# A change to a kernel

A Trainium2 kernel in raw Bass. Each change is traced through the code before it is run; then its result is given, and at the end why.

## The inputs

From the reference program:

~~~python
D_MODEL = 2048
BATCH = 1
SEQ = 256
DEPTH = 1
DEC_BATCH = 8
DEC_SEQ = 4
PAST_LEN = 256
PAGE_SIZE = 128
GDN_HEADS = 8
GDN_DK = 128
GDN_DV = 128
GDN_CONV = 4
GDN_CHUNK = 64
GDN_QK_W = GDN_HEADS * GDN_DK
GDN_V_W = GDN_HEADS * GDN_DV
DSA_HEADS = 8
DSA_KV_HEADS = 2
DSA_HEAD_DIM = 128
IDX_HEADS = 8
IDX_DIM = 64
IDX_SCALE = IDX_HEADS ** -0.5 * IDX_DIM ** -0.5
DSA_TOPK = 256
Q_BLOCK = 128
ROPE_THETA = 500000.0
ROPE_FRACTION = 4
D_FF = 5632
FFN_CONV = 3
NORM_EPS = 1e-6
kernel_name = "hybrid_gdn_dsa_convffn_decode_step"
~~~

The reference program's inputs, by name, type and shape:

~~~text
x_prompt: float32 [1, 256, 2048]
x_sample: float32 [8, 4, 2048]
c_prompt: float32 [1, 2048]
c_sample: float32 [8, 2048]
cache_k: float32 [1, 20, 128, 2, 128]
cache_v: float32 [1, 20, 128, 2, 128]
cache_idx_k: float32 [1, 20, 128, 64]
page_table: int32 [8, 2]
state_gdn: float32 [1, 8, 8, 128, 128]
state_gdn_conv: float32 [1, 8, 3, 3072]
state_ffn_conv: float32 [1, 8, 2, 11264]
w_ada: float32 [1, 2048, 12288]
b_ada: float32 [1, 12288]
g_norm1: float32 [1, 2048]
w_in: float32 [1, 2048, 10328]
w_gdn_conv: float32 [1, 4, 3072]
a_log: float32 [1, 8]
dt_bias: float32 [1, 8]
g_gdn_norm: float32 [1, 128]
w_gdn_out: float32 [1, 1024, 2048]
w_dsa_out: float32 [1, 1024, 2048]
w_o: float32 [1, 2048, 2048]
g_norm2: float32 [1, 2048]
w_up: float32 [1, 2048, 11264]
w_ffn_conv: float32 [1, 3, 11264]
b_ffn_conv: float32 [1, 11264]
w_down: float32 [1, 5632, 2048]
g_final: float32 [2048]
~~~

## The kernel

This version passes the check below. Parts that the changes do not touch are left out, as marked.

~~~python
from contextlib import ExitStack
import numpy as np
import concourse.bass as bass
from concourse import mybir
P = 128
D_MODEL, SEQ, DB, TS = 2048, 256, 8, 4
PAGE, PAST, NPOOL = 128, 256, 20
H, DK, CONV = 8, 128, 4
QH, KV, HD = 8, 2, 128
IH, ID = 8, 64
D_FF, FCONV = 5632, 3
ROPE_THETA, EPS = 500000.0, 1e-6
NS = DB * TS
N = SEQ + NS
NC = 1 + DB
NCP = NC + NC % 2
KT = D_MODEL // P
KS, CT = 4, 2
SLOT = KS * CT * P
RAW, RAW_I, RAW_M, RAW_A = 8, 6, 7, 4
RING, RING_I, RING_M, RING_A = 4, 3, 2, 2
QKV_T, Z_T, DSA_T = 3 * H, H, 16
# ... lines 23 to 25 left out
HB = 4
# ... lines 27 to 34 left out
V_BADA = 0
V_G1 = V_BADA + 6 * KT
# ... lines 37 to 42 left out
V_ALL = V_GN + 1
PHASES = [("ada1", 2 * KT // CT * (KT // KS)), ("small", KT // KS), ("dsa", DSA_T // CT * (KT // KS)), ("z", Z_T // CT * (KT // KS)),
          ("qkv", QKV_T // CT * (KT // KS)), ("ada2", 4 * KT // CT * (KT // KS)),
          ("out", (KT // CT) * (2 * (KT // KS) + 2 * (H // KS))), ("wo", KT // CT * (KT // KS)),
          ("ffn", NCH * 2 * FC // CT * (KT // KS) + (NCH - 1) * KT // CT), ("last", KT // CT)]
BASE = {}
_b = 0
for _n, _c in PHASES:
# ... lines 51 to 57 stand in the diff
LO_TILE = (12, 13, 14, 15, 10, 11, 8, 9)
# ... lines 59 to 66 stand in the diff
    n, s = divmod(j, KT // KS)
    if N_DSA <= n < N_Z:
# ... lines 69 to 78 stand in the diff
KIND = [(k, FILL[:j].count(k)) for j, k in enumerate(FILL)]
TB = 2
AK, AS = KS // TB, KT * TB // KS
D_AT = [j for j, (k, _) in enumerate(KIND) if k == "D"]
A_LAST = [j for j, (k, i) in enumerate(KIND) if k == "A" and i % AS == AS - 1]
TURN_AT = {a + 1: g for g, a in enumerate(A_LAST)}
# ... lines 85 to 91 stand in the diff
HALVES = (0, P // 2)
NPAIR, QST = H // 2, 22
NPOS = NPAIR * PST + NTAIL
QUAD_POS = [1 + i * (NPAIR * PST - 2) // (2 * QST) for i in range(2 * QST)]
def fill_gaps():
    w = {"A": 4 * CT * P, "D": 24 * N}
    total, at, gaps = sum(w[k] for k in FILL), 0, [[] for _ in range(NPOS)]
# ... lines 99 to 105 left out
def quad_at(p):
    return divmod(QUAD_POS.index(p), QST) if p in QUAD_POS else None
def mix_slot(j):
    kind, i = KIND[j]
    if kind == "A":
        return BASE["ada2"] + TB * (KT // KS) * (i // AS) + i % AS // TB
# ... lines 112 to 117 stand in the diff
_b = BASE["ffn"]
for _n, (_c, _k) in enumerate(SUPERS):
    BASE[f"up{_n}"] = _b
    _b += _k * 2 * FC // CT * (KT // KS)
    BASE[f"dn{_n}"] = _b
# ... lines 123 to 129 left out
def ffn_slots():
    per, up_of = 4 * (KT // KS) + KT // CT, (0, KT // KS, 2 * (KT // KS) + KT // CT, 3 * (KT // KS) + KT // CT)
    out = []
    for first, count in SUPERS:
# ... lines 134 to 211 left out
def decoder_step(nc, A, O):
    f32, f32r, i32 = mybir.dt.float32, mybir.dt.float32r, mybir.dt.int32
    ALU, ACT, AX = mybir.AluOpType, mybir.ActivationFunctionType, mybir.AxisListType
    ds = bass.ds
    ctx = ExitStack()
    with ctx:
        base0 = ((nc.sbuf_base + 31) // 32) * 32
        class Place:
            def __init__(self, at):
                self.at = at
            def take(self, name, shape, dt=f32):
                size = 4 * int(np.prod(shape[1:]))
                t = nc.alloc_sbuf_tensor_at(name, shape, dt, offset=self.at)
                self.at += (size + 31) // 32 * 32
                return t
# ... lines 227 to 230 left out
        for name, size in CONST_SIZE.items():
# ... lines 232 to 236 left out
        ident, ones = cv["ident"], cv["ones"]
# ... lines 238 to 245 left out
        vec = fixed.take("vec", [P, V_ALL])
        ada = fixed.take("ada", [P, 6 * KT, NC])
        c_f = fixed.take("c_f", [P, KT, NCP])
# ... lines 249 to 251 left out
        h_hi = fixed.take("h_hi", [P, KT, N], f32r)
        h_lo = fixed.take("h_lo", [P, KT, N], f32r)
# ... lines 254 to 265 left out
        raw, rest, w_hi = three(raw_a, raw_b, raw_c), three(rest_a, rest_b, rest_c), three(hi_a, hi_b, hi_c)
        rest_at = fixed.at
# ... lines 268 to 271 left out
        pd = Place(rest_at).take("pd", [P, KT, N])
# ... lines 273 to 276 left out
        cond_2 = (cond_t, cond_u)
        qkv = pl.take("qkv", [P, QKV_T, N])
# ... lines 279 to 333 left out
        tp = Place(tail_at)
# ... lines 335 to 343 left out
        amul = np_.take("amul", [P, KT, NC])
# ... lines 345 to 347 left out
        tt = gp.take("tt", [P, 8, P])
        dec = Place(gp.at).take("dec", [P, 4, P])
        x_p = gp.take("x_p", [P, 4, P])
# ... lines 351 to 367 stand in the diff
        ttc = gq.take("ttc", [P, 8, BL])
        b_c = r_1[:, 0, :].rearrange("p (c n) -> p c n", c=4)
        nv_1 = gq.take("nv_1", [P, 2, P])
        gs = Place(dead_at)
        kv_s = gs.take("kv_s", [P, 2, P])
        kq_b = gq.take("kq_b", [P, 4, DB, 2 * TS])
# ... lines 374 to 390 left out
        NT = 2 * H + 2
# ... lines 392 to 408 left out
        mix = Place(qkv_at + 2 * H * N * 4).take("mix_hi", [P, KT, N], f32r)
# ... lines 410 to 424 left out
        bank = [ctx.enter_context(nc.psum_tensor(f"bank{i}", [P, 512], f32)) for i in range(8)]
        hs_p = bank[2][:, :].rearrange("p (k n) -> p k n", k=KT)
        def sem(name):
            return ctx.enter_context(nc.semaphore(name))
        raw_in = [sem(f"raw_in{i}") for i in range(RAW)]
        raw_free = [sem(f"raw_free{i}") for i in range(RAW)]
        hi_ready = sem("hi_ready")
        lo_ready = sem("lo_ready")
        ring_free = sem("ring_free")
        cond_cp = sem("cond_cp")
        cond_done = sem("cond_done")
        grp_free = [sem(f"grp_free{i}") for i in range(4)]
        c_in = sem("c_in")
        const_in, x_in, out_done = sem("const_in"), sem("x_in"), sem("out_done")
# ... lines 439 to 441 left out
        xr_ready, sq_sum = sem("xr_ready"), sem("sq_sum")
        x_in2 = sem("x_in2")
        h_t, h_hi_ready, h_lo_ready = sem("h_t"), sem("h_hi_ready"), sem("h_lo_ready")
        hs_t, hs_hi, hs_lo = sem("hs_t"), sem("hs_hi"), sem("hs_lo")
        conv_w, conv_y, conv_used, conv_z = sem("conv_w"), sem("conv_y"), sem("conv_used"), sem("conv_z")
        small_done = sem("small_done")
        row_dve, row_act = sem("row_dve"), sem("row_act")
        G = {n: sem("gdn_" + n) for n in (
            "pe rq tr sq ssq ln rowm e dec kend nv t bt xs us s1c r1 o rs root on ot og oh ol spout").split()}
        Q = {n: sem("quad_" + n) for n in "pe kqv e dec nv t bt xs ksc r us o rs root on up og oh ol".split()}
        sin, sout = [sem("quad_sin0"), sem("quad_sin1")], [sem("quad_sout0"), sem("quad_sout1")]
# ... lines 453 to 456 left out
        ada_free, pd_done, mix_part, mix_cast = sem("ada_free"), sem("pd_done"), sem("mix_part"), sem("mix_cast")
        X = {n: sem("dsa_" + n) for n in (
            "load raw rot rotd v l8 iwt iwd sw idx rel acc iqm sidx srel ssc newk ikl kvl vt vtd clr qm "
            "s m p pn pt ptm pts o on ot end outd").split()}
        g_sig, mix_done = sem("g_sig"), sem("mix_done")
        x_done = sem("x_done")
# ... lines 463 to 472 stand in the diff
                used[s_] += (groups - s_ + sets - 1) // sets
# ... lines 474 to 485 stand in the diff
            if name == "go":
                j, per_j = 2 * g + 1, 2 * per
            elif name == f"dn{len(SUPERS) - 1}":
                j, per_j = last_down(g, SUPERS[-1][1] - 1), 0
            elif name[:2] == "dn":
                k = SUPERS[int(name[2])][1]
                j, per_j = k * g + k - 1, k * per
            else:
                j, per_j = 4 * g + 3, 4 * per
# ... lines 495 to 509 stand in the diff
            return 3 if (name, j) == ("go", 1) else 1
        def raw_of(name, r):
            return raw_m[r] if name == "mix" else raw[r]
        def rest_in(name, r):
            return rest_m[r] if name == "mix" else rest[r]
        def wait_fill(eng, j):
            r, use = raw_at("mix", j)
            eng.wait_ge(raw_free[r], use + 2)
# ... lines 518 to 525 left out
        def _(sp):
            def load(r, use, slot):
                sp.wait_ge(raw_free[r], use + 1)
                sp.dma_start(raw[r].rearrange("p k c -> p (k c)"),
                             A["stream"][ds(slot, 1), :, :].rearrange("s p n -> (s p) n")).then_inc(raw_in[r], 16)
            def load_one(r, use, at, ring=raw):
                sp.wait_ge(raw_free[r], use + 1)
                sp.dma_start(ring[r].rearrange("p k c -> p (k c)"), A["stream"][at, :, :]).then_inc(raw_in[r], 16)
            def load_rows(r, use, at, k):
                sp.wait_ge(raw_free[r], use + 1)
                sp.dma_start(raw_m[r].rearrange("p (g k) c -> p g (k c)", g=TB),
                             A["stream"][ds(at, TB, step=KT // KS), :, k * AK * CT * P:(k + 1) * AK * CT * P].rearrange("s p n -> p s n")).then_inc(raw_in[r], 16)
# ... lines 538 to 540 left out
            def gather_ik(k):
                b, g, pid = page_of(k)
                u = ID * (b % 2)
                sp.dma_start(ik_c[u:u + ID, b // 2, PAGE * g:PAGE * (g + 1)],
                              A["cik"][ds(pid, 1), :, :].rearrange("s p n -> (s p) n")).then_inc(X["ikl"], 16)
            def gather_kv(k):
                b, g, pid = page_of(k)
                sp.dma_start(kt_c[:, b, :, PAGE * g:PAGE * (g + 1)],
                              A["ck"][ds(pid, 1), :, :].rearrange("s p (k n) -> (s p) k n", k=KV)).then_inc(X["kvl"], 16)
                sp.dma_start(v_c[:, b, g, :],
# ... lines 551 to 565 stand in the diff
                        if j == RAW_I - 1:
                            sp.dma_start(consts[:, CONST_1:], A["consts"][:, CONST_1:]).then_inc(const_in, 16)
                        if j == RAW_I:
                            sp.wait_ge(X["load"], 16)
                        if 0 <= j - RAW_I < 8:
                            gather_ik(2 * (j - RAW_I))
# ... lines 572 to 575 left out
                if n == 2:
                    after = {GAPS[QUAD_POS[s * QST + 6 + hq]][0]: (s, hq) for s in range(2) for hq in range(4)}
                    for j in range(NFILL):
                        if j - RAW_M in after:
                            s, hq = after[j - RAW_M]
                            sp.wait_ge(Q["pe"], q_pe(s, "kss", hq))
                            sp.dma_start(st[:, hq % 2, :, :].rearrange("p b n -> p (b n)"),
# ... lines 583 to 589 stand in the diff
                            load_rows(r, use, mix_slot(j), KIND[j][1] % TB)
                        else:
                            load_one(r, use, mix_slot(j), raw_m)
                    continue
                if n == 3:
                    for j in range(BASE["ffn"] - BASE["go"]):
                        r, use = raw_at("go", j)
                        if j == 5:
                            last = max(k for k in range(NFILL) if raw_at("mix", k)[0] == 6)
                            sp.wait_ge(raw_free[6], raw_at("mix", last)[1] + 2)
                            sp.wait_ge(G["pe"], g_pe(NPAIR - 1, "s2"))
# ... lines 601 to 608 left out
            for j, at in enumerate(ffn_slots()):
                r, use = raw_at("ffn", j)
                load_one(r, use, at)
            for part, (k0, k1) in enumerate(((0, 5), (5, 10), (10, 14), (14, KT))):
                sp.wait_ge(y_ready, k1)
                sp.dma_start(O["y"][:, k0 * N:k1 * N], x[:, k0:k1, :].rearrange("p k n -> p (k n)")).then_inc(out_done, 16)
            sp.wait_ge(out_done, 16 * (7 + 4))
            sp.wait_ge(G["spout"], 16 * NPAIR)
            for m in range(2):
                sp.wait_ge(sout[m], 16 * H // 2)
        @block.gpsimd
        def _(pool):
            for r in range(RAW):
                pool.sem_inc(raw_free[r], 1)
            pool.sem_inc(ring_free, RING)
            pool.sem_inc(sq_used, 2)
            pool.sem_inc(h_lo_ready, HB)
            def lo(name, j, i=0, per=0):
                r, _ = raw_at(name, j, i, per)
                q, cnt = split_at(name, j, i, per)
                pool.wait_ge(hi_ready, cnt + 1)
                nc.gpsimd.tensor_tensor(rest_in(name, r), raw_of(name, r), w_hi[q].bitcast(f32), ALU.subtract).then_inc(lo_ready, 1)
            def run(name, first, count, per):
# ... lines 632 to 637 stand in the diff
                PS = nc.gpsimd.tensor_scalar
                PS(out, sums, 1.0 / DK, EPS, ALU.mult, ALU.add)
                pool.drain()
                nc.gpsimd.tensor_tensor(out, out, cv["nhalf"].to_broadcast(out.shape), ALU.pow).then_inc(done, 1)
# ... lines 642 to 659 left out
        def _(act):
# ... lines 661 to 669 left out
            def hi(name, j, i=0, per=0):
                r, use = raw_at(name, j, i, per)
                q, cnt = split_at(name, j, i, per)
                act.wait_ge(raw_in[r], use * 16 + 16)
                act.wait_ge(ring_free, cnt + freed(name, j))
                if (name, j) == ("go", 3):
                    last = max(k for k in range(NFILL) if raw_at("mix", k)[0] == 5)
                    act.wait_ge(raw_free[5], raw_at("mix", last)[1] + 2)
                A_(w_hi[q], raw_of(name, r), ACT.Copy).then_inc(hi_ready, 1)
# ... lines 679 to 686 left out
            def rms(n):
                act.wait_ge(ssq_ready, n + 1)
                A_(bank[7][:, 0:N], bank[7][:, 0:N], ACT.Ln, bias=eps_c, scale=1.0 / D_MODEL)
                act.drain()
                A_(bank[7][:, 0:N], bank[7][:, 0:N], ACT.Exp, scale=-0.5).then_inc(rs_ready, 1)
            def square_quad(q):
                act.wait_ge(x_in if q < 2 else x_in2, 16)
                A_(sq1[:, 4 * q:4 * q + 4, :], x[:, 4 * q:4 * q + 4, :], ACT.Square).then_inc(sq_ready, 1)
            def round_pair(m):
                act.wait_ge(h_t, m + 1)
                act.wait_ge(xr_ready, m // 2 + 1)
                act.wait_ge(h_lo_ready, 2 * m + 2)
                for k in (2 * m, 2 * m + 1):
                    A_(h_hi[:, k, 0:SEQ], x[:, k, 0:SEQ], ACT.Identity, scale=amul[:, k, 0:1], bias=ada[:, k, 0:1])
                    last = A_(hf[:, k % HB, :], x[:, k, 0:SEQ], ACT.Identity, scale=amul[:, k, 0:1], bias=ada[:, k, 0:1])
                last.then_inc(h_hi_ready, 2)
            def round_samples(b):
                act.wait_ge(hs_t, b + 1)
                A_(h_hi[:, 4 * b:4 * b + 4, SEQ:], hs[:, 4 * b:4 * b + 4, :], ACT.Copy).then_inc(hs_hi, 1)
            def tiles_round():
                for k in range(KT):
                    if k in (0, 4):
                        act.wait_ge(hs_t, 5 + k // 4)
                        ks = slice(0, 4) if k == 0 else slice(4, KT)
                        A_(h_hi[:, ks, SEQ:], hs_p[:, ks, :], ACT.Copy).then_inc(hs_hi, 1)
                    act.wait_ge(h_t, KT // CT + k + 1)
                    A_(h_hi[:, k, 0:SEQ], bank[4 + k % 3][:, 0:SEQ], ACT.Identity,
# ... lines 714 to 733 stand in the diff
                elif j == 4 * N_IN:
                    hi("mix", 0)
            def state_load(s, hq):
# ... lines 737 to 740 left out
            def quad_tiles(s):
                for m, t in enumerate((H, 0)):
                    A_(kq_b[:, :, :, TS * m:TS * (m + 1)], qkv[:, t + 4 * s:t + 4 * s + 4, SEQ:].rearrange("p h (t b) -> p h b t", b=DB), ACT.Copy)
                for m, t in enumerate((H, 2 * H)):
# ... lines 745 to 752 stand in the diff
                A_(ln_t[:, :, :].rearrange("p m n -> p (m n)"), bank[7][:, 0:2 * NT], ACT.Ln, bias=eps_c)
                act.drain()
                A_(tb[:, T_N, :], ln_t[:, 0, :], ACT.Exp, scale=0.5)
                A_(ik_t[:, :], ln_t[:, 0, :], ACT.Exp, scale=-1.0)
                A_(tb[:, T_C, :], ln_t[:, 1, :], ACT.Exp, scale=-0.5).then_inc(G["ln"], 1)
            def raw_copy(n):
# ... lines 759 to 765 left out
                last.then_inc(X["raw"], 1)
# ... lines 767 to 837 left out
            for n in range(1, N_IN + 1):
# ... lines 839 to 895 left out
                if n == U_0:
                    act.wait_ge(conv_z, 1)
                    act.dma_start(ccx[:, :, 0:HI_S], A["gdn_hist"].rearrange("p (t n) -> p t n", t=QKV_T)).then_inc(const_in, 16)
                if N_QKV <= n - 1 < N_IN - 1:
                    silu_tiles(n - 1)
                hi_in(j + 3)
                if n == N_IN - 4:
# ... lines 903 to 908 stand in the diff
                    first_norms()
            def pair_norm(u):
                act.wait_ge(G["o"], u + 1)
# ... lines 912 to 918 left out
            def pair_round(u):
                act.wait_ge(G["og"], u + 1)
                A_(og[:, 2 * u:2 * u + 2, 0:SEQ], z[:, 2 * u:2 * u + 2, 0:SEQ], ACT.Copy).then_inc(G["oh"], 1)
# ... lines 922 to 977 left out
            def gate_tiles(j):
                what, m, _ = D_GROUPS[D_LAST[j]]
# ... lines 980 to 1012 left out
            for m in range(KT // CT):
# ... lines 1014 to 1020 left out
                if m % 4 == 3:
                    k0 = m // 4 * (KT // 2)
# ... lines 1023 to 1098 left out
        def _(dve):
            V = nc.vector
            T_, S_, STT, CP = V.tensor_tensor, V.tensor_scalar, V.scalar_tensor_tensor, V.tensor_copy
            row = lambda a: a.rearrange("p k n -> p (k n)")
            def cond_copy(n):
# ... lines 1104 to 1120 stand in the diff
                T_(sq1[:, t:t + 2, :], sq1[:, t:t + 2, :], sq1[:, t + 2:t + 4, :], ALU.add)
                dve.drain()
                T_(sq1[:, t, :], sq1[:, t, :], sq1[:, t + 1, :], ALU.add).then_inc(sq_sum, 1)
            def scale_x(q):
                xq = x[:, 4 * q:4 * q + 4, :]
                T_(xq, xq, bank[7][:, 0:N].unsqueeze(1).to_broadcast([P, 4, N]), ALU.mult).then_inc(xr_ready, 1)
            def lo_pair(m):
                k = 2 * m
                dve.wait_ge(h_hi_ready, k + 2)
                T_(h_lo[:, k:k + 2, 0:SEQ], hf[:, k % HB:k % HB + 2, :], h_hi[:, k:k + 2, 0:SEQ].bitcast(f32),
                   ALU.subtract).then_inc(h_lo_ready, 2)
            tb4 = lambda a: a.rearrange("p k (t b) -> p k t b", b=DB)
            of_b = lambda a: a.unsqueeze(2).to_broadcast([P, 4, TS, DB])
            def samples(b):
                k = slice(4 * b, 4 * b + 4)
                dve.drain()
                T_(tb4(hs[:, k, :]), tb4(x[:, k, SEQ:]), of_b(amul[:, k, 1:NC]), ALU.mult)
                dve.drain()
                T_(tb4(hs[:, k, :]), tb4(hs[:, k, :]), of_b(ada[:, k, 1:NC]), ALU.add).then_inc(hs_t, 1)
            def lo_samples(b):
                k = slice(4 * b, 4 * b + 4)
# ... lines 1142 to 1172 stand in the diff
            dve.drain()
            tb16 = lambda a: a.rearrange("p k (t b) -> p k t b", b=DB)
            of_b16 = lambda a: a.unsqueeze(2).to_broadcast([P, KT, TS, DB])
            def second_scale():
                STT(amul[:, :, :], ada[:, 4 * KT:5 * KT, :], 1.0, vec[:, V_G2:V_G2 + KT].unsqueeze(2).to_broadcast([P, KT, NC]), ALU.add, ALU.mult)
# ... lines 1178 to 1183 left out
            def second_lo_samples(ks, n):
                dve.wait_ge(hs_hi, n)
                T_(h_lo[:, ks, SEQ:], hs_p[:, ks, :], h_hi[:, ks, SEQ:].bitcast(f32), ALU.subtract).then_inc(hs_lo, 1)
            def second_lo(k):
                dve.wait_ge(h_hi_ready, KT + k + 1)
                STT(h_lo[:, k, 0:SEQ], bank[4 + k % 3][:, 0:SEQ], ada[:, 3 * KT + k, 0:1], h_hi[:, k, 0:SEQ].bitcast(f32),
                    ALU.add, ALU.subtract).then_inc(h_lo_ready, 1)
# ... lines 1191 to 1211 left out
            def cos_part(n):
                m = TURNED.index(n)
                bs, _ = grp("in", 2, n)
                tiles, kind = turned_tiles(m)
# ... lines 1216 to 1224 left out
            def sin_part(n):
                m = TURNED.index(n)
                tiles, kind = turned_tiles(m)
# ... lines 1228 to 1276 left out
            sets = [(sc_p[:, 0:P], wk_p[:, 0:P], top8[:, 0, :]), (sc_p[:, P:], wk_p[:, P:], top8[:, 1, :]),
# ... lines 1278 to 1384 left out
                dve.sem_inc(X["end"], 1)
# ... lines 1386 to 1568 left out
            def gated_sparse(j):
                what, m, _ = D_GROUPS[D_LAST[j]]
# ... lines 1571 to 1862 left out
            for n, (first, count) in enumerate(SUPERS):
# ... lines 1864 to 1866 left out
                for m in range(KT // CT):
# ... lines 1868 to 1872 left out
                    dve.sem_inc(grp_free[bs], 1)
                    dve.sem_inc(down_done, 1)
            dve.wait_ge(rs_ready, 3)
            for k in range(KT):
                STT(x[:, k, :], x[:, k, :], vec[:, V_GF + k:V_GF + k + 1], bank[7][:, 0:N], ALU.mult, ALU.mult).then_inc(y_ready, 1)
        @block.tensor
        def _(pe):
# ... lines 1880 to 1883 left out
            def wait_rest(name, j, i, per):
                _, cnt = split_at(name, j, i, per)
                pe.wait_ge(lo_ready, cnt + 1)
            def cond(n, s_):
# ... lines 1888 to 1896 stand in the diff
                r, use = raw_at("mix", j)
                if s_ == 0:
                    pe.wait_ge(cond_cp, 2 * KT // CT + g + 3)
                pe.wait_ge(raw_in[r], use * 16 + 16)
                for q in range(KS):
                    last = MM(bank[2][32 * q:32 * q + NCP, 0:CT * P], c_f[:, AK * s_ + q // TB, :], raw_m[r][:, AK * (q % TB) + q // TB, :],
# ... lines 1903 to 1914 stand in the diff
                r, _ = raw_at(name, j, i, per)
                q, cnt = split_at(name, j, i, per)
                pe.wait_ge(hi_ready, cnt + 1)
                for k in range(KS):
                    if tiles is not None:
                        pe.wait_ge(h_lo_ready, tiles + k + 1)
                    for c in range(CT):
                        w_ = w_hi[q][:, k, c * P:(c + 1) * P]
                        MM(banks[c][:, 0:N], w_, hi_of(k), start=(first and k == 0), stop=False)
                        ins = MM(banks[c][:, 0:N], w_, lo_of(k), start=False, stop=False)
                wait_rest(name, j, i, per)
                for k in range(KS):
                    for c in range(CT):
                        ins = MM(banks[c][:, 0:N], rest_in(name, r)[:, k, c * P:(c + 1) * P], hi_of(k),
                                 start=False, stop=(last_ and k == KS - 1))
                        if k == 0 and c == 0:
                            ins.then_inc(ring_free, 1)
                ins.then_inc(raw_free[r], 1)
            def group(name, sets, g, j0, nslots, hi_t, lo_t, i=0, per_g=0, per_j=0, norm=None, chunk=None, mixed=False):
                bs, cnt = grp(name, sets, g, i, per_g)
# ... lines 1935 to 1946 left out
            def norm_part(n, s_):
                pe.wait_ge(sq_ready, 4 + (n - 1) * KT + s_ + 1)
                MM(bank[7][:, 0:N], ones, sq[:, s_ % 2, :], start=False, stop=(s_ == KT - 1)).then_inc(sq_used, 1)
# ... lines 1950 to 1955 left out
                pe.sem_inc(ssq_ready, 1)
            def first_sum(q):
                pe.wait_ge(sq_sum, q + 1)
# ... lines 1959 to 1974 stand in the diff
                pe.wait_ge(X["raw"], m + 1)
                if m:
                    pe.wait_ge(X["rotd"], m)
                for _, c in tiles:
# ... lines 1979 to 1984 stand in the diff
                for hg in range(2):
                    ins = MM(bank[6][:, 2 * IH + hg:2 * IH + hg + 1], lhs8[:, hg, :],
                             ones[0:IH, 0:1], start=True, stop=True)
# ... lines 1988 to 2081 left out
            def token_rows():
                pe.wait_ge(row_act, 2)
                pe.wait_ge(G["rq"], 1)
                pe.wait_ge(X["end"], UNITS)
# ... lines 2086 to 2094 left out
            def token_sums(part):
                m, t = 1 - part // 2, H * (part // 2)
                pe.wait_ge(G["sq"], part // 2 + 1)
                if part == 0:
# ... lines 2099 to 2105 stand in the diff
                ins.then_inc(G["ssq"], 1)
            def between(n, s_):
                u = n - U_0
# ... lines 2109 to 2134 left out
                        pe.wait_ge(X["rotd"], len(TURNED))
                    unit_scores(u + 1)
            for n in range(N_IN):
                bs, cnt = grp("in", 2, n)
# ... lines 2139 to 2152 stand in the diff
                         s_ == 0, s_ == KT // KS - 1)
                    between(n, s_)
            def quad_read(s, k):
# ... lines 2156 to 2158 left out
            def fill_turn(g, done):
                pe.wait_ge(cond_cp, 2 * KT // CT + g + 4)
                pe.wait_ge(*(quad_read(*done) if done else (G["ln"], 1)))
# ... lines 2162 to 2166 left out
                last.then_inc(cond_done, 1)
            dh, dl = (lambda k: do_r[:, k, :]), (lambda k: do_r[:, LO_TILE[k], :])
            def fill(j, done):
# ... lines 2170 to 2172 left out
                else:
                    n, s_ = D_SLOTS[i]
                    what, m, size = D_GROUPS[n]
                    if i == 0:
                        bs, cnt = grp("in", 2, N_IN - 1)
# ... lines 2178 to 2195 left out
            def pair_pe(u, k):
                part = lambda t, ch: qkv[:, t + 2 * u + ch // 2, (ch % 2) * P:(ch % 2 + 1) * P]
                if k == 0:
# ... lines 2199 to 2201 left out
                    else:
                        bs, cnt = grp("in", 2, N_IN - 2)
# ... lines 2204 to 2360 left out
            done, turned = None, 0
            for p in range(NPOS):
                if pair_at(p):
                    pair_pe(*pair_at(p))
                if quad_at(p):
                    if turned:
                        pe.wait_ge(ada_free, turned)
                    done = quad_at(p)
# ... lines 2369 to 2394 left out
            for n, (first, count) in enumerate(SUPERS):
# ... lines 2396 to 2407 left out
                else:
                    for m in range(2):
                        bs, cnt = grp(dn, 2, m)
# ... lines 2411 to 2430 left out
def kernel(**inputs):
    import concourse.bacc as bacc
    from concourse.bass_utils import run_bass_kernel_spmd
    I = {k: np.asarray(v) for k, v in inputs.items()}
# ... lines 2435 to 2438 left out
    small = np.concatenate([ik_w, ik_w, pad(a_w, 32), pad(b_w, 32), pad(iw_w, 64)], 1)
# ... lines 2440 to 2513 left out
~~~

## The check

Each version is built for the chip and then run in the instruction-level simulator with its race detector on. The run must end, and the outputs must be finite and agree with the reference within bounds. A version can fail by a data race, a semaphore race, a deadlock, NaN or inf, wrong values, a read of memory that it has not written, or a refusal by the build. The simulator fills memory that was never written with NaN and refuses most reads of bytes that still belong to an earlier tile.

## Change 1, to the kernel above

~~~diff
--- before.py
+++ after.py
@@ -51,7 +51,6 @@
     BASE[_n] = _b
     _b += _c
 NSLOTS = _b
-BASE["in"] = BASE["small"]
 N_DSA, N_Z, N_QKV, N_IN = 1, 1 + DSA_T // CT, (DSA_T + Z_T) // CT, 1 + (DSA_T + Z_T + QKV_T) // CT
 D_ORDER = (6, 7, 4, 5, 0, 1, 2, 3)
 TURNED = (0, 1, 2, 3, 5, 6, 7, 8)
@@ -59,8 +58,24 @@
 U_0 = 10
 UNITS = KV + QH
 ADA_GROUP = [n // 2 + (n % 2) * (KT // CT) for n in range(2 * KT // CT)]
-SQUARE_AT, RMS_AT, XR_AT, PAIR_AT = 3, 7, 8, 9
-SAMPLE_AT = {9: 0, 10: 1, 13: 2}
+N_EARLY = 3
+EARLY = [(e % N_EARLY, e // N_EARLY) for e in range(N_EARLY * (KT // KS))]
+EARLY_AT = {(7, 0): (0,), (8, 0): (1,), (9, 0): (2,), (10, 0): (3,), (11, 0): (4,), (12, 0): (5,), (14, 0): (6,), (15, 4): (7, 8)}
+E_IN = N_EARLY * (KT // KS - 1)
+LEAD = 3
+def first_loads():
+    run = []
+    for n in range(2 * KT // CT):
+        for s_ in range(KT // KS + 1):
+            run += [("early", e) for e in EARLY_AT.get((n, s_), ())]
+            if s_ < KT // KS:
+                run.append(("ada1", 4 * n + s_))
+    for e in range(E_IN):
+        p = run.index(("early", e))
+        run.insert(max(0, p - LEAD), run.pop(p))
+    return run
+FIRST = first_loads()
+FIRST_AT = {what: p for p, what in enumerate(FIRST)}
 def ada_slot(j):
     return 4 * ADA_GROUP[j // 4] + j % 4
 def in_slot(j):
@@ -69,10 +84,11 @@
         return BASE["dsa"] + D_ORDER[n - N_DSA] * (KT // KS) + s
     if n == N_IN - 1:
         return BASE["qkv"] - KT // KS + s
-    return BASE["in"] + j + (KT // KS if n >= N_QKV else 0)
-NA, ND = 4 * KT // CT * (KT // KS), (KT // CT) * (2 * (KT // KS) + H // KS)
-FILL = "DAADAADAADAAD" * (ND // 5)
-D_GROUPS = [g for m in range(KT // CT) for g in (("gd", m, KT // KS), ("ds", m, H // KS))] + [("gg", m, KT // KS) for m in range(KT // CT)]
+    return BASE["small"] + j + (KT // KS if n >= N_QKV else 0)
+NA, ND = 4 * KT // CT * (KT // KS), (KT // CT) * (2 * (KT // KS) + H // KS) - len(EARLY)
+FILL = ("DAADAADAADAA" * 3 + "DAADAADAADAAD") * (ND // 17)
+D_GROUPS = [g for m in range(KT // CT) for g in (("gd", m, KT // KS), ("ds", m, H // KS)) if m >= N_EARLY or g[0] == "ds"] \
+    + [("gg", m, KT // KS) for m in range(KT // CT)]
 D_SLOTS = [(n, s) for n, (_, _, k) in enumerate(D_GROUPS) for s in range(k)]
 NFILL = NA + ND
 assert FILL.count("A") == NA and FILL.count("D") == ND == len(D_SLOTS)
@@ -85,7 +101,8 @@
 TURN_COL = 4 * P - CT * TB * NCP
 D_LAST = {j: D_SLOTS[i][0] for j, (k, i) in enumerate(KIND) if k == "D" and D_SLOTS[i][1] == D_GROUPS[D_SLOTS[i][0]][2] - 1}
 assert all(KIND[j][0] == "D" for j in TURN_AT)
-BASE["mix"] = BASE["ada2"]
+BASE["in"] = len(FIRST)
+BASE["mix"] = BASE["in"] + len(EARLY) - E_IN + 4 * N_IN
 BASE["go"] = BASE["mix"] + NFILL
 assert BASE["go"] + 2 * (KT // CT) == BASE["wo"]
 PST, NTAIL = 21, 5
@@ -112,6 +129,9 @@
     n, s = D_SLOTS[i]
     what, m, _ = D_GROUPS[n]
     return BASE["out"] + 12 * m + {"gg": 0, "gd": 4, "ds": 10}[what] + s
+def early_slot(e):
+    m, s = EARLY[e]
+    return BASE["out"] + 12 * m + 4 + s
 def go_slot(j):
     return BASE["out"] + 12 * (j // 2) + 8 + j % 2
 SUPERS = ((0, 4), (4, 4), (8, 3))
@@ -351,17 +371,22 @@
         x_c = x_p[:, 0, :].rearrange("p (c n) -> p c n", c=4)
         kend = gp.take("kend", [P, 4, P])
         assert gp.at <= rest_at
-        sq_ = Place(rest_at)
-        sqp = sq_.take("sqp", [P, 2 * H, SEQ])
+        sq_ = Place(rest_at + 4 * CT * N_EARLY * N)
+        sqp_k = sq_.take("sqp_k", [P, H, SEQ])
         sqs = sq_.take("sqs", [P, 2 * H, NS])
         assert sq_.at <= qkv_at
         gq = Place(tail_at)
         st = gq.take("st", [P, 2, DB, P])
         rows_q = Place(gq.at).take("rows_q", [H, 4, H, NS])
         kmask = gq.take("kmask", [P, DB, P])
+        sqp_2 = (sqp_k, Place(gq.at).take("sqp_q", [P, H, SEQ]))
         qkd = gq.take("qkd", [P, 4, P])
         o_t = gq.take("o_t", [P, 4, P])
         u_t = gq.take("u_t", [P, 2, P])
+        assert gq.at >= tp.at
+        park_a = Place(gq.at).take("park_a", [P, CT * N_EARLY - 1, N])
+        park = [park_a[:, t, :] for t in range(CT * N_EARLY - 1)] + [qkv[:, QKV_T - 4, :]]
+        assert gq.at + 4 * (CT * N_EARLY - 1) * N <= nc.sbuf_usable_end
         st_p = gq.take("st_p", [P, 2, P])
         st_fin = gq.take("st_fin", [P, 2, P])
         r_1 = gq.take("r_1", [P, 2, P])
@@ -463,10 +488,11 @@
         tap_done, tap_used, y_done, sil_done = sem("tap_done"), sem("tap_used"), sem("y_done"), sem("sil_done")
         act_done, act_hi_done, act_ready, down_done = sem("act_done"), sem("act_hi_done"), sem("act_ready"), sem("down_done")
         hist_in, hist_z = sem("hist_in"), sem("hist_z")
-        y_ready = sem("y_ready")
+        y_ready, parked, bias_done = sem("y_ready"), sem("parked"), sem("bias_done")
+        E_BANK = (0, 2, 6)
         used = [0] * 4
         gbase = {}
-        for name, groups, sets in (("ada1", KT // CT, 2), ("in", N_IN, 2), ("go", KT // CT, 4), ("wo", KT // CT, 3),
+        for name, groups, sets in (("in", N_IN, 2), ("go", KT // CT, 4), ("wo", KT // CT, 3),
                                    ("up0", 16, 2), ("dn0", 8, 2), ("up1", 16, 2), ("dn1", 8, 2), ("up2", 12, 2), ("dn2", 8, 2)):
             gbase[name] = list(used)
             for s_ in range(sets):
@@ -474,12 +500,13 @@
         def grp(name, sets, g, i=0, per=0):
             return g % sets, gbase[name][g % sets] + g // sets + i * (per // sets)
         stretches, uses = [], [0] * RAW
-        for first, end, size in ((0, BASE["in"], RAW), (BASE["in"], BASE["ada2"], RAW_I), (BASE["mix"], BASE["go"], RAW_M), (BASE["go"], NSLOTS, RAW)):
+        for first, end, size in ((0, BASE["in"], RAW), (BASE["in"], BASE["mix"], RAW_I), (BASE["mix"], BASE["go"], RAW_M), (BASE["go"], NSLOTS, RAW)):
             stretches.append((first, end, size, list(uses)))
             for s_ in range(end - first):
                 uses[s_ % size] += 1
         def raw_at(name, j, i=0, per=0):
-            s_ = BASE[name] + j
+            s_ = BASE[name] + j if name not in ("ada1", "early", "in") else BASE["in"] + len(EARLY) - E_IN + j if name == "in" \
+                else FIRST_AT[name, j] if (name, j) in FIRST_AT else BASE["in"] + j - E_IN
             first, _, size, before = next(t for t in stretches if t[0] <= s_ < t[1])
             return (s_ - first) % size, before[(s_ - first) % size] + (s_ - first) // size + i * (per // size)
         def wait_group(eng, name, g, i=0, per=0):
@@ -495,15 +522,17 @@
             r, use = raw_at(name, j, i, per_j)
             eng.wait_ge(raw_free[r], use + 2)
         def split_at(name, j, i=0, per=0):
+            if name == "early":
+                return j % RING_I, j
             if name == "in":
-                return j % RING_I, j
+                return (len(EARLY) + j) % RING_I, len(EARLY) + j
             if name == "mix":
-                return (KIND[j][1] + 1) % RING_M, 4 * N_IN + KIND[j][1]
+                return (KIND[j][1] + 1) % RING_M, len(EARLY) + 4 * N_IN + KIND[j][1]
             s_ = BASE[name] + j
-            return (s_ + RING - 1) % RING, s_ - BASE["in"] - NA + i * per
-        assert BASE["go"] % RING == 0 and 4 * N_IN % RING_I == 1 and ND % RING_M == 0
+            return (s_ + RING - 1) % RING, s_ - BASE["go"] + len(EARLY) + 4 * N_IN + ND + i * per
+        assert BASE["go"] % RING == 0 and (len(EARLY) + 4 * N_IN) % RING_I == 1 and ND % RING_M == 0
         def freed(name, j):
-            if name == "in":
+            if name in ("early", "in"):
                 return 1 + RING - RING_I
             if name == "mix":
                 return 1 + RING - RING_M if KIND[j][1] else RING - RING_M
@@ -551,15 +580,18 @@
                               A["cv"][ds(pid, 1), :, :].rearrange("s p n -> (s p) n")).then_inc(X["kvl"], 16)
             for n, (first, end, size, before) in enumerate(stretches):
                 if n == 0:
-                    for j in range(BASE["in"]):
-                        r, use = raw_at("ada1", j)
-                        load_one(r, use, ada_slot(j))
-                        if j in (9, 13):
-                            k0, done = (0, x_in) if j == 9 else (KT // 2, x_in2)
+                    for what in FIRST:
+                        r, use = raw_at(*what)
+                        load_one(r, use, ada_slot(what[1]) if what[0] == "ada1" else early_slot(what[1]))
+                        if what in (("ada1", 2), ("ada1", 4)):
+                            k0, done = (0, x_in) if what[1] == 2 else (KT // 2, x_in2)
                             sp.dma_start(x[:, k0:k0 + KT // 2, :].rearrange("p k n -> p (k n)"),
                                          A["x"][:, k0 * N:(k0 + KT // 2) * N]).then_inc(done, 16)
                     continue
                 if n == 1:
+                    for e in range(E_IN, len(EARLY)):
+                        r, use = raw_at("early", e)
+                        load_one(r, use, early_slot(e))
                     for j in range(4 * N_IN):
                         r, use = raw_at("in", j)
                         load_one(r, use, in_slot(j))
@@ -583,7 +615,7 @@
                                          A["state"][4 * s + (hq + 2) % 4, :, :]).then_inc(sin[hq % 2], 16)
                         r, use = raw_at("mix", j)
                         if j == 5:
-                            sp.wait_ge(ring_free, RING + 4 * N_IN - 1)
+                            sp.wait_ge(ring_free, RING + len(EARLY) + 4 * N_IN - 1)
                         if j == 6:
                             sp.wait_ge(raw_free[5], raw_at("mix", 5)[1] + 1)
                         if KIND[j][0] == "A":
@@ -632,6 +664,8 @@
                 with pool.Fori(0, count // per) as i:
                     for j in range(per):
                         lo(name, first + j, i, per)
+            for e in range(len(EARLY)):
+                lo("early", e)
             for j in range(4 * N_IN):
                 lo("in", j)
             def root_of_mean(out, sums, done):
@@ -714,20 +748,48 @@
                        bias=ada[:, 3 * KT + k, 0:1]).then_inc(h_hi_ready, 1)
             def early_ln():
                 A_(rsq_s[:, :], eps_c, ACT.Ln, bias=eps_c)
-            for n in range(2 * KT // CT):
-                if SQUARE_AT <= n < SQUARE_AT + 4:
-                    square_quad(n - SQUARE_AT)
-                if n == RMS_AT:
-                    act.wait_ge(const_in, 48)
-                    rms(0)
-                if PAIR_AT <= n:
-                    round_pair(n - PAIR_AT)
-                if n - 1 in SAMPLE_AT:
-                    round_samples(SAMPLE_AT[n - 1])
-            for j in range(RING_I):
-                hi("in", j)
-            round_pair(KT // CT - 1)
+            def keep_early(g):
+                r, use = raw_at("early", len(EARLY) - N_EARLY + g)
+                act.wait_ge(raw_free[r], use + 2)
+                for c in range(CT):
+                    last = A_(park[CT * g + c], bank[E_BANK[g] + c][:, 0:N], ACT.Copy)
+                last.then_inc(parked, 1)
+            def early_gates():
+                act.wait_ge(X["o"], UNITS)
+                for g in range(N_EARLY):
+                    for c in range(CT):
+                        last = A_(pd[:, CT * g + c, :], park[CT * g + c], ACT.Sigmoid)
+                    last.then_inc(g_sig, 1)
+            for q in range(4):
+                square_quad(q)
+            act.wait_ge(const_in, 48)
+            rms(0)
+            round_pair(0)
+            round_pair(1)
+            round_samples(0)
+            hi("early", 0)
+            round_pair(2)
+            hi("early", 1)
+            hi("early", 2)
+            round_pair(3)
+            round_samples(1)
+            hi("early", 3)
+            round_pair(4)
+            hi("early", 4)
+            hi("early", 5)
+            round_pair(5)
+            round_samples(2)
+            hi("early", 6)
+            round_pair(6)
+            for e in (7, 8, 9):
+                hi("early", e)
+            round_pair(7)
             round_samples(3)
+            hi("early", 10)
+            hi("early", 11)
+            for g in range(N_EARLY):
+                hi("in", g)
+                keep_early(g)
             def hi_in(j):
                 if j < 4 * N_IN:
                     hi("in", j)
@@ -745,8 +807,8 @@
                     last = A_(kv_s[:, m, :].rearrange("p (h n) -> p h n", h=4), qkv[:, t + 4 * s:t + 4 * s + 4, SEQ:], ACT.Copy)
                 last.then_inc(Q["kqv"], 1)
             def first_squares(m):
-                for t in (8 * m, 8 * m + 4):
-                    A_(sqp[:, t:t + 4, :], qkv[:, t:t + 4, 0:SEQ], ACT.Square)
+                for t in (0, 4):
+                    A_(sqp_2[m][:, t:t + 4, :], qkv[:, 8 * m + t:8 * m + t + 4, 0:SEQ], ACT.Square)
                 A_(sqs[:, 8 * m:8 * m + 8, :], qkv[:, 8 * m:8 * m + 8, SEQ:], ACT.Square).then_inc(G["sq"], 1)
             def first_norms():
                 act.wait_ge(G["ssq"], 4)
@@ -903,6 +965,8 @@
                     act.wait_ge(G["rq"], 1)
                     state_load(0, 0)
                     state_load(0, 1)
+                if n == N_IN - 4:
+                    early_gates()
                 if n in (N_IN - 4, N_IN - 3):
                     first_squares(n - N_IN + 4)
                 if n == N_IN - 1:
@@ -1104,17 +1168,17 @@
                 wait_group(dve, "ada1", n)
                 if n >= 2:
                     dve.wait_ge(cond_done, n - 1)
-                CP(cond_2[n % 2][:, :], bank[2 * (n % 2)][:, 0:CT * P]).then_inc(cond_cp, 1)
-            def cond_bias(m):
-                k = CT * m
-                halves = lambda a: a[:, 0:2 * KT, :].rearrange("p (q k) n -> p q k n", q=2)[:, :, k:k + CT, :]
-                dve.wait_ge(cond_done, 2 * m + 2)
-                T_(halves(ada), bank[2 * (m % 2) + 1][:, 0:CT * 2 * NCP].rearrange("p (c q n) -> p q c n", c=CT, q=2)[:, :, :, 0:NC],
-                   vec[:, V_BADA:V_BADA + 2 * KT].rearrange("p (q k) -> p q k", q=2)[:, :, k:k + CT].unsqueeze(3).to_broadcast([P, 2, CT, NC]),
-                   ALU.add).then_inc(grp_free[m % 2], 1)
-                dve.drain()
-                STT(amul[:, k:k + CT, :], ada[:, KT + k:KT + k + CT, :], 1.0, vec[:, V_G1 + k:V_G1 + k + CT].unsqueeze(2).to_broadcast([P, CT, NC]),
-                    ALU.add, ALU.mult).then_inc(h_t, 1)
+                CP(cond_2[n % 2][:, :], bank[4 + n % 2][:, 0:CT * P]).then_inc(cond_cp, 1)
+            def cond_bias(n):
+                m, q = divmod(n, 2)
+                k = 2 * m + q * KT
+                dve.wait_ge(cond_done, n + 1)
+                T_(ada[:, k:k + CT, :], bank[4 + q][:, CT * P:CT * P + CT * NCP].rearrange("p (c n) -> p c n", c=CT)[:, :, 0:NC],
+                   vec[:, V_BADA + k:V_BADA + k + CT].unsqueeze(2).to_broadcast([P, CT, NC]), ALU.add).then_inc(bias_done, 1)
+                if q:
+                    dve.drain()
+                    STT(amul[:, k - KT:k - KT + CT, :], ada[:, k:k + CT, :], 1.0,
+                        vec[:, V_G1 + k - KT:V_G1 + k - KT + CT].unsqueeze(2).to_broadcast([P, CT, NC]), ALU.add, ALU.mult).then_inc(h_t, 1)
             def add_squares(q):
                 t = 4 * q
                 dve.wait_ge(sq_ready, q + 1)
@@ -1142,31 +1206,36 @@
                 dve.wait_ge(hs_hi, b + 1)
                 T_(h_lo[:, k, SEQ:], hs[:, k, :], h_hi[:, k, SEQ:].bitcast(f32), ALU.subtract).then_inc(hs_lo, 1)
             for n in range(2):
-                V.memset(bank[2 * n][:, 0:CT * P], 0.0)
+                V.memset(bank[4 + n][:, 0:CT * P], 0.0)
             dve.drain()
             dve.sem_inc(cond_cp, 2)
             for n in range(2 * KT // CT):
                 if n >= 1:
                     cond_copy(n - 1)
-                if n >= 3 and n % 2 == 1:
-                    if n == 3:
+                    if n == 1:
                         dve.wait_ge(const_in, 48)
-                    cond_bias((n - 3) // 2)
-                if n > PAIR_AT:
-                    lo_pair(n - PAIR_AT - 1)
-                if n - 2 in SAMPLE_AT:
-                    lo_samples(SAMPLE_AT[n - 2])
-                if SQUARE_AT <= n < SQUARE_AT + 4:
-                    add_squares(n - SQUARE_AT)
-                if XR_AT <= n < XR_AT + 4:
-                    if n == XR_AT:
+                    cond_bias(n - 1)
+                if n in (2, 3):
+                    add_squares(2 * n - 4)
+                    add_squares(2 * n - 3)
+                if n in (4, 5):
+                    if n == 4:
                         dve.wait_ge(rs_ready, 1)
-                    scale_x(n - XR_AT)
-                if n in SAMPLE_AT:
-                    samples(SAMPLE_AT[n])
+                    scale_x(2 * n - 8)
+                    scale_x(2 * n - 7)
+                if n == 5 or n in (8, 12):
+                    samples(n // 4 - 1)
+                if n == 5:
+                    lo_pair(0)
+                if n == 6:
+                    lo_pair(1)
+                    lo_samples(0)
+                if n >= 7 and n % 2:
+                    lo_pair((n - 3) // 2)
+                if n in (9, 13):
+                    lo_samples((n - 5) // 4)
             cond_copy(2 * KT // CT - 1)
-            lo_pair(KT // CT - 2)
-            cond_bias(KT // CT - 1)
+            cond_bias(2 * KT // CT - 1)
             samples(3)
             lo_pair(KT // CT - 1)
             lo_samples(3)
@@ -1888,9 +1957,11 @@
                 r, use = raw_at("ada1", 4 * n + s_)
                 if s_ == 0:
                     pe.wait_ge(cond_cp, n + 1)
+                    if n >= 2:
+                        pe.wait_ge(bias_done, n - 1)
                 pe.wait_ge(raw_in[r], use * 16 + 16)
                 for k in range(KS):
-                    last = MM(bank[2 * (n % 2)][32 * k:32 * k + NCP, 0:CT * P], c_f[:, s_ * KS + k, :], raw[r][:, k, :],
+                    last = MM(bank[4 + n % 2][32 * k:32 * k + NCP, 0:CT * P], c_f[:, s_ * KS + k, :], raw[r][:, k, :],
                               start=(s_ == 0), stop=(s_ == KT // KS - 1))
                 last.then_inc(raw_free[r], 1)
             def cond_rows(j, g, s_):
@@ -1903,12 +1974,9 @@
                               start=(s_ == 0), stop=(s_ == AS - 1))
                 last.then_inc(raw_free[r], 1)
             def turn(n):
-                m, q = divmod(n, 2)
-                bs, cnt = grp("ada1", 2, m)
                 pe.wait_ge(cond_cp, n + 3)
-                pe.wait_ge(grp_free[bs], cnt + 1)
-                for c in range(CT):
-                    last = MM(bank[2 * bs + 1][:, (2 * c + q) * NCP:(2 * c + q + 1) * NCP], cond_2[n % 2][:, c * P:(c + 1) * P],
+                for c in range(CT):
+                    last = MM(bank[4 + n % 2][:, CT * P + c * NCP:CT * P + (c + 1) * NCP], cond_2[n % 2][:, c * P:(c + 1) * P],
                               cv["fold1"], start=True, stop=True)
                 last.then_inc(cond_done, 1)
             def slot(name, j, hi_of, lo_of, banks, first, last_, i=0, per=0, tiles=None):
@@ -1959,16 +2027,31 @@
                 last = MM(bank[7][:, 0:N], ones, sq1[:, 4 * q, :], start=(q == 0), stop=(q == 3))
                 if q == 3:
                     last.then_inc(ssq_ready, 1)
+            def early(e):
+                g, s_ = EARLY[e]
+                if (g, s_) == (2, 0):
+                    pe.wait_ge(xr_ready, 4)
+                pe.wait_ge(hs_lo, s_ + 1)
+                pe.wait_ge(h_hi_ready, (s_ + 1) * KS)
+                slot("early", e, lambda k: h_hi[:, s_ * KS + k, :], lambda k: h_lo[:, s_ * KS + k, :], (bank[E_BANK[g]], bank[E_BANK[g] + 1]),
+                     s_ == 0, s_ == KT // KS - 1, tiles=HB + s_ * KS)
             pe.wait_ge(c_ready, 1)
             for n in range(2 * KT // CT):
                 for s_ in range(KT // KS):
+                    for e in EARLY_AT.get((n, s_), ()):
+                        early(e)
                     cond(n, s_)
                     if s_ == 0 and n >= 1:
                         if n == 1:
                             pe.wait_ge(const_in, 48)
                         turn(n - 1)
-                    if s_ == 3 and SQUARE_AT <= n < SQUARE_AT + 4:
-                        first_sum(n - SQUARE_AT)
+                    if s_ == 3 and n in (2, 3):
+                        first_sum(2 * n - 4)
+                        first_sum(2 * n - 3)
+            early(E_IN - 2)
+            turn(2 * KT // CT - 1)
+            for e in range(E_IN - 1, len(EARLY)):
+                early(e)
             def rotate(n):
                 m = TURNED.index(n)
                 tiles, kind = turned_tiles(m)
@@ -1979,6 +2062,7 @@
                     ins = MM(bank[4 + c][:, 0:N], rotm[:, kind, :], rt[:, c, :], start=True, stop=True)
                 ins.then_inc(X["rot"], 1)
             def weights_t():
+                pe.wait_ge(parked, N_EARLY)
                 pe.wait_ge(X["l8"], 1)
                 for c in range(2):
                     tr(bank[6][:, c * IH:(c + 1) * IH], sm_iw[:, c * P:(c + 1) * P], IH)
@@ -2099,7 +2183,7 @@
                     pe.wait_ge(X["end"], UNITS)
                 c = part % 2
                 for h in range(H):
-                    MM(bank[7][:, m * NT + c * H + h:m * NT + c * H + h + 1], sqp[:, t + h, c * P:(c + 1) * P], ones[:, 0:1],
+                    MM(bank[7][:, m * NT + c * H + h:m * NT + c * H + h + 1], sqp_2[part // 2][:, h, c * P:(c + 1) * P], ones[:, 0:1],
                        start=True, stop=True)
                 ins = MM(bank[7][:, m * NT + 2 * H + c:m * NT + 2 * H + c + 1],
                          sqs[:, t + 4 * c:t + 4 * c + 4, :].rearrange("p h n -> p (h n)"), ones[:, 0:1], start=True, stop=True)
@@ -2139,14 +2223,8 @@
                 banks = (bank[2 * bs], bank[2 * bs + 1])
                 pe.wait_ge(grp_free[bs], cnt + 1)
                 for s_ in range(KT // KS):
-                    if n == 0:
-                        pe.wait_ge(hs_lo, s_ + 1)
-                        pe.wait_ge(h_lo_ready, HB + (s_ + 1) * KS)
-                        pe.wait_ge(h_hi_ready, (s_ + 1) * KS)
-                    if (n, s_) == (0, 0):
-                        pe.wait_ge(cond_cp, 2 * KT // CT + 1)
-                    if (n, s_) == (0, 1):
-                        turn(2 * KT // CT - 1)
+                    if s_ == 0 and n < 2:
+                        pe.wait_ge(parked, n + 1)
                     if (n, s_) == (1, 0):
                         pe.wait_ge(const_in, 64)
                     slot("in", 4 * n + s_, lambda k: h_hi[:, s_ * KS + k, :], lambda k: h_lo[:, s_ * KS + k, :], banks,
~~~

### Trace

1. Hunks in order.
- `BASE["in"]` is redefined, with new `EARLY` (12 slots), `FIRST`, `FILL`, `D_GROUPS` and `early_slot`.
- Layout: `sqp` splits into `sqp_k` and `sqp_q`. `park` is five tiles of `park_a` plus `qkv` tile 20.
- New semaphores `parked` and `bias_done`. `E_BANK = (0, 2, 6)`. The ada1 groups leave `grp_free`.
- `raw_at`, `split_at` and `freed` are recounted.
- SP gets a new load order and earlier `x` loads. Pool gets 12 `lo("early")`.
- ACT gets a new prologue, `keep_early`, `early_gates` and `first_squares` on `sqp_2`.
- DVE: cond banks move to 4/5, with `cond_bias` per group and a new schedule.
- PE: `cond` and `turn` on banks 4/5, `early`, and `parked` waits.

2. Do the asserts hold?
- N_IN = 25, NA = 128, ND = 80 − 12 = 68.
- One `FILL` period has 17 D and 32 A, and 4 periods give 68 and 128. Every eighth A is followed by a D.
- `len(FIRST)` = 64 + 9 = 73, mix = 73 + 3 + 100 = 176, go = 372, and 372 + 16 = 388 = `BASE["wo"]`.
- 372 % 4 = 0, 112 % 3 = 1, 68 % 2 = 0.
- The go split count is 12 + 100 + 68 = 180. The old value was 372 − 64 − 128 = 180.
- The two new address asserts depend on left-out sizes. `sq_` ends 6912 + 8192 + 2048 = 17152 bytes past `rest_at`, against 18432 before.

3. Can the raw ring block?
- After the `LEAD` moves, e0..e8 sit at positions 25, 30, 35, 40, 45, 50, 59, 68, 69. Each is consumed within 4 positions, inside the ring of 8.
- In stretch 1, e9, e10 and e11 take slots 0, 1, 2, and in0, in1, in2 take slots 3, 4, 5.
- e9 needs ada slot 63 (position 72, slot 0), which PE frees before `early(7)`.
- in6 lands on slot 3 and still waits for in0, so the gathers that start at `j == RAW_I` keep their old ordering point.

4. Banks 4/5: can PE and DVE touch one bank together?
- `cond_cp` starts at 2 and is m+3 after `cond_copy(m)`. `turn(n)` waits for n+3, so the copy has finished.
- `cond_bias(n)` waits `cond_done ≥ n+1`, which means `turn(n)` is done.
- `cond(n+2, 0)` waits `bias_done ≥ n+1`, which means `cond_bias(n)` is done.
- The Trainium skill, PSUM — Partial Sum Buffer, says a first matmul clears the bits of the whole bank on the quadrants it writes. `turn(n)` runs after group n closes and before group n+2 opens with `start=True`, so no sum is lost.
- `turn` writes columns 256:276, so the memset zeros in 0:256 survive. For n = 15, q = 1 and k = 30, matching `ADA_GROUP[15]` = 15.

5. Do the first trips form a wait cycle?
- `first_sum(0, 1)` at PE (2,3) needs `add_squares` at DVE n = 2. That follows `cond_bias(1)`, which is fed by `turn(1)` at PE (2,0).
- `rs_ready` at DVE n = 4 follows `first_sum(3)` at PE (3,3).
- `early(0)` at (7,0) needs `hs_lo ≥ 1` and `h_lo_ready ≥ 8`. Both come from DVE n = 6, which needs nothing of PE later than `turn(5)`.
- `samples(0/1/2)` at n = 5/8/12 read `amul` from `cond_bias(3/7/11)`, each issued earlier on DVE, and `samples` opens with a drain.
All four arrows point backwards.

6. Middle trips.
- `early(3)` at (10,0) needs `lo_pair(3)` and `lo_samples(1)` at DVE n = 9. `round_pair(3)` follows `hi` of e1 and e2, which want `ring_free` ≥ 3 and 4, and the semaphore starts at 4.
- `early(6)` at (14,0) needs `lo_pair(5)` and `lo_samples(2)` at n = 13. `round_pair(5)` follows `hi` e5, which needs 7 and is met after e2.

7. Last trips.
- ACT runs `hi` e9 before `round_pair(7)`. It needs `ring_free ≥ 11` (e6) and slot 0, both met before `turn(15)`.
- `early(7)` has s_ = 2 and needs `h_lo_ready ≥ 16`, from `lo_pair(5)`.
- Then come `turn(15)`, `cond_bias(15)`, `h_t` = 8 and `round_pair(7)`. `early(9)` gets `hs_lo` = 4 and `h_hi_ready` = 16.
- `hi("in", g)` needs 14, 15, 16, supplied by e9, e10, e11, none of which needs `parked`.
No cycle appears.

8. Early banks.
- Group 2 writes bank 7, which `scale_x` reads. `pe.wait_ge(xr_ready, 4)` closes that.
- `keep_early(g)` waits `raw_free ≥ use+2` of e9+g, carried by that group's last matmul. The PSUM page states that matmuls complete in program order.
- In-groups 0 and 1 wait `parked` ≥ 1 and 2 for banks 0/1 and 2/3, and `weights_t` waits for 3.
- `rotate` on banks 4/5 follows `early(9)`, whose `hs_lo ≥ 4` is issued after `cond_bias(15)`.
- Other early users of banks 6/7 are left out.

9. Removed waits.
- The `hs_lo`, `h_lo_ready` and `h_hi_ready` waits moved into `early`, ahead of every in-slot.
- `gbase["in"]` is now 0, so the first wait is 1, the value `turn(0)` used to meet. The initial increment is left out.

10. Does `sqp_q` destroy parked data?
- It starts at `qkd` and spans 8192 bytes. `qkd`, `o_t` and `u_t` fill 2048 + 2048 + 1024 = 5120 bytes, so it covers 3072 bytes of `park_a` (tiles 0 to 2).
- `early_gates` reads them at n = 21, and `first_squares(1)` overwrites them at n = 22. Both run on ACT, and between them `hi("in", 94)` waits for the `ring_free` of PE's slot in 91, which had waited for the `hi_ready` of in 91, issued after `early_gates`. The read comes first.
- Whether `tp` tensors under `sqp_q` are still live at n = 22 is left out.

11. `qkv` tile 20 and `pd`.
- Tile 20 appears to belong to in-group 22, and the code that writes it is left out. `keep_early(2)` writes it under the name `qkv`, and the Sigmoid reads it under the same name at n = 21.
- `pd` tiles 0 to 5 (6912 bytes at `rest_at`) lie where `first_squares(0)` wrote at the same point before, and `act.wait_ge(X["o"], UNITS)` now precedes them.
- What shares those bytes in the DSA phase is left out.

12. `D_GROUPS` now opens ds0, ds1, ds2, gd3. `early_gates` raises `g_sig` three times, so a count by m is unchanged. The bank-release wait between two consecutive "ds" groups is in lines 2178 to 2195, which are left out.

13. Weighing.
- The printed lines give consistent asserts, no wait cycle, and a guard on every new PSUM handover.
- The remaining risks are possible races on unseen lines: consecutive ds groups, and aliases under `sqp_q` and tile 20. None is shown by the printed code.
- The riskiest visible access is the early write to bank 7, closed by `pe.wait_ge(xr_ready, 4)` before it and by `parked` after it.
- The forecast is a pass, with a data race as the next most likely result.

Verdict before the run: it passes the check (chance of passing: 52 in 100).

### Result

The version passed the check. It also gave the right result on a Trainium2 chip.

## Why change 1 passed

A near version failed with a data race:

~~~text
PsumBankConflict: PSUM bank conflict (core 0): PE WRITE(bank4) and the earlier DVE READ(bank4) both use PSUM bank 4, partitions 0-31, and nothing orders them: the earlier instruction is DVE instruction #2 and engine PE is only synchronized with DVE instructions through #1.
Prior Instruction I-5498 : DVE TensorCopy wait:S[raw_free3]>=2 out=[dt.float32@cond_t_55_set:[[256, 128], [1, 256]]] in=[dt.float32@bank4_set:[[512, 128], [1, 256]]]  update:S[cond_cp]++1
[cut]
~~~

From that version to this one (the hunks that bear on the fault; 4 others are left out):

~~~diff
--- before.py
+++ after.py
@@ -1169,15 +1169,15 @@
                 if n >= 2:
                     dve.wait_ge(cond_done, n - 1)
-                CP(cond_2[n % 2][:, :], bank[4][:, CT * P * (n % 2):CT * P * (n % 2 + 1)]).then_inc(cond_cp, 1)
-            def cond_bias(m):
-                k = CT * m
-                halves = lambda a: a[:, 0:2 * KT, :].rearrange("p (q k) n -> p q k n", q=2)[:, :, k:k + CT, :]
-                dve.wait_ge(cond_done, 2 * m + 2)
-                T_(halves(ada), bank[5][:, TURN_W * (m % 2):TURN_W * (m % 2) + CT * 2 * NCP].rearrange("p (c q n) -> p q c n", c=CT, q=2)[:, :, :, 0:NC],
-                   vec[:, V_BADA:V_BADA + 2 * KT].rearrange("p (q k) -> p q k", q=2)[:, :, k:k + CT].unsqueeze(3).to_broadcast([P, 2, CT, NC]),
-                   ALU.add).then_inc(grp_free[m % 2], 1)
-                dve.drain()
-                STT(amul[:, k:k + CT, :], ada[:, KT + k:KT + k + CT, :], 1.0, vec[:, V_G1 + k:V_G1 + k + CT].unsqueeze(2).to_broadcast([P, CT, NC]),
-                    ALU.add, ALU.mult).then_inc(h_t, 1)
+                CP(cond_2[n % 2][:, :], bank[4 + n % 2][:, 0:CT * P]).then_inc(cond_cp, 1)
+            def cond_bias(n):
+                m, q = divmod(n, 2)
+                k = 2 * m + q * KT
+                dve.wait_ge(cond_done, n + 1)
+                T_(ada[:, k:k + CT, :], bank[4 + q][:, CT * P:CT * P + CT * NCP].rearrange("p (c n) -> p c n", c=CT)[:, :, 0:NC],
+                   vec[:, V_BADA + k:V_BADA + k + CT].unsqueeze(2).to_broadcast([P, CT, NC]), ALU.add).then_inc(bias_done, 1)
+                if q:
+                    dve.drain()
+                    STT(amul[:, k - KT:k - KT + CT, :], ada[:, k:k + CT, :], 1.0,
+                        vec[:, V_G1 + k - KT:V_G1 + k - KT + CT].unsqueeze(2).to_broadcast([P, CT, NC]), ALU.add, ALU.mult).then_inc(h_t, 1)
             def add_squares(q):
                 t = 4 * q
@@ -1206,5 +1206,6 @@
                 dve.wait_ge(hs_hi, b + 1)
                 T_(h_lo[:, k, SEQ:], hs[:, k, :], h_hi[:, k, SEQ:].bitcast(f32), ALU.subtract).then_inc(hs_lo, 1)
-            V.memset(bank[4][:, :], 0.0)
+            for n in range(2):
+                V.memset(bank[4 + n][:, 0:CT * P], 0.0)
             dve.drain()
             dve.sem_inc(cond_cp, 2)
@@ -1956,7 +1958,9 @@
                 if s_ == 0:
                     pe.wait_ge(cond_cp, n + 1)
+                    if n >= 2:
+                        pe.wait_ge(bias_done, n - 1)
                 pe.wait_ge(raw_in[r], use * 16 + 16)
                 for k in range(KS):
-                    last = MM(bank[4][32 * k:32 * k + NCP, CT * P * (n % 2):CT * P * (n % 2 + 1)], c_f[:, s_ * KS + k, :], raw[r][:, k, :],
+                    last = MM(bank[4 + n % 2][32 * k:32 * k + NCP, 0:CT * P], c_f[:, s_ * KS + k, :], raw[r][:, k, :],
                               start=(s_ == 0), stop=(s_ == KT // KS - 1))
                 last.then_inc(raw_free[r], 1)
@@ -1971,10 +1975,7 @@
                 last.then_inc(raw_free[r], 1)
             def turn(n):
-                m, q = divmod(n, 2)
-                bs, cnt = grp("ada1", 2, m)
                 pe.wait_ge(cond_cp, n + 3)
-                pe.wait_ge(grp_free[bs], cnt + 1)
-                for c in range(CT):
-                    last = MM(bank[5][:, TURN_W * bs + (2 * c + q) * NCP:TURN_W * bs + (2 * c + q + 1) * NCP], cond_2[n % 2][:, c * P:(c + 1) * P],
+                for c in range(CT):
+                    last = MM(bank[4 + n % 2][:, CT * P + c * NCP:CT * P + (c + 1) * NCP], cond_2[n % 2][:, c * P:(c + 1) * P],
                               cv["fold1"], start=True, stop=True)
                 last.then_inc(cond_done, 1)
~~~

The riskiest place is the handover between PE and DVE of the ada1 groups, which move to PSUM banks 4 and 5. The rule comes from the Trainium skill, PSUM — Partial Sum Buffer: two engines on one bank and 32-partition quadrant collide even on disjoint columns.

The near version put both parities in one bank: `bank[4][32 * k:32 * k + NCP, CT * P * (n % 2):CT * P * (n % 2 + 1)]`. `cond_cp` starts at 2, so `pe.wait_ge(cond_cp, n + 1)` asks 2 for n = 1 and passes at once, while `cond_copy(0)` reads columns 0:256 of the same bank. The message names that read: DVE TensorCopy I-5498 from `bank4` into `cond_t`. The PE write is cut from the message. In the printed PE loop `turn(0)` follows `cond(1, 0)` and waits for `cond_cp` 3, which orders every later matmul after the copy, so the unordered write is a matmul of `cond(1, 0)`, and partitions 0-31 fit its k = 0.

This version uses `bank[4 + n % 2]`, so group n+1 writes the bank that DVE is not reading. Group n's bank is handed on in three steps. `turn(n)` waits `cond_cp` n+3, raised by `cond_copy(n)`. `cond_bias(n)` waits `cond_done` n+1. `cond(n+2, 0)` is held by `pe.wait_ge(bias_done, n - 1)`, which asks n+1 and is met by `cond_bias(n)`. No run without only that wait is shown. The original kernel was protected by the same parity, `bank[2 * (n % 2)]`.

The trace in hindsight. Step 4 decided it, with the chain `cond_cp`, `cond_done`, `bias_done`; it did not say that the bank parity separates `cond(n+1)` from `cond_copy(n)`.

Step 3 holds in "Each is consumed within 4 positions": e7 sits at position 68, and PE reaches it only after ada1 slots 61 to 63 (positions 70, 71, 72), the last of them 4 ahead; for each of the other eight the farthest load that PE takes first is 3 ahead. 

Steps 2, 8, 9, 10, 11 and 12 rested partly on left-out lines, and the tile 20 group was a guess. The pass settles the address asserts, the aliases under `sqp_q`, tile 20, `pd` and the consecutive ds groups for this check.

To carry over. When double-buffered accumulation groups are moved to other PSUM banks, check that the group PE writes and the group DVE reads lie in different banks, not in different columns of one bank and quadrant. Then check that each reuse of a bank waits on an increment that covers its last reader.
